# A change to a kernel

A Trainium2 kernel in Tile. Each change is traced through the code before it is run; then its result is given, and at the end why.

## The inputs

From the reference program:

~~~python
D_MODEL = 1024
BATCH = 1
SEQ = 1024
DEPTH = 2
GRID_W = 64
CTX_LEN = 256
HEAD_DIM = 64
ROPE_THETA = 10000.0
NORM_EPS = 1e-6
NEG_INF = -1e30
GLA_HEADS = 4
GLA_DK = 32
GLA_DV = 64
GLA_RANK = 16
GLA_NORMALIZER = 16.0
GLA_CHUNK = 64
GLA_W = GLA_HEADS * GLA_DV
SWA_HEADS = 8
SWA_KV_HEADS = 2
SWA_GROUP = SWA_HEADS // SWA_KV_HEADS
SWA_WINDOW = 128
SWA_BLOCK = 128
SWA_W = SWA_HEADS * HEAD_DIM
RWKV_HEADS = 4
RWKV_N = 64
RWKV_W = RWKV_HEADS * RWKV_N
RWKV_W_RANK = 64
RWKV_A_RANK = 64
RWKV_G_RANK = 128
RWKV_GN_EPS = 64e-5
MIX_W = GLA_W + SWA_W + RWKV_W
D_FF = -(-8 * D_MODEL // (3 * 256)) * 256
GLA_SIZES = (GLA_HEADS * GLA_DK, GLA_HEADS * GLA_DK, GLA_W, GLA_W, GLA_RANK, GLA_RANK)
SWA_SIZES = (SWA_W, SWA_KV_HEADS * HEAD_DIM, SWA_KV_HEADS * HEAD_DIM)
RWKV_SIZES = (RWKV_W, RWKV_W, RWKV_W, RWKV_W_RANK, RWKV_W_RANK, RWKV_A_RANK, RWKV_A_RANK, RWKV_G_RANK)
GLA_COLS = sum(GLA_SIZES)
SWA_COLS = sum(SWA_SIZES)
RWKV_COLS = sum(RWKV_SIZES)
def setup_inputs(seed: int = 0) -> dict:
    key = jax.random.key(seed)
    ks = iter(jax.random.split(key, 40))
    nrm = lambda shape, scale: scale * jax.random.normal(next(ks), shape, jnp.float32)
    L, D = DEPTH, D_MODEL
    shift_base = jnp.array([0.25, 0.5, 0.25], jnp.float32)[None, :, None]
    return {
        'x': nrm((BATCH, SEQ, D), 1.0),
        'c': nrm((BATCH, D), 1.0),
        'ctx': nrm((BATCH, CTX_LEN, D), 1.0),
        'c_ctx': nrm((D,), 1.0),
        'ada_w': nrm((L, D, 6 * D), 0.5 * D ** -0.5),
        'ada_b': nrm((L, 6 * D), 0.02),
        'norm_mix_g': 1.0 + nrm((L, D), 0.05),
        'norm_ffn_g': 1.0 + nrm((L, D), 0.05),
        'w_in': nrm((L, D, IN_COLS), D ** -0.5),
        'w_out': nrm((L, MIX_W, D), MIX_W ** -0.5),
        'gla_decay_w': nrm((L, 2, GLA_RANK, GLA_HEADS * GLA_DK), GLA_RANK ** -0.5),
        'gla_decay_b': nrm((L, 2, GLA_HEADS * GLA_DK), 0.1),
        'gla_norm_g': 1.0 + nrm((L, GLA_DV), 0.05),
        'swa_sink': nrm((L, SWA_HEADS), 0.5),
        'rwkv_shift_w': shift_base + nrm((L, 3, RWKV_COLS), 0.05),
        'rwkv_w0': -1.0 + nrm((L, 2, RWKV_W), 0.5),
        'rwkv_w2': nrm((L, 2, RWKV_W_RANK, RWKV_W), RWKV_W_RANK ** -0.5),
        'rwkv_a0': nrm((L, 2, RWKV_W), 0.1),
        'rwkv_a2': nrm((L, 2, RWKV_A_RANK, RWKV_W), RWKV_A_RANK ** -0.5),
        'rwkv_g2': nrm((L, RWKV_G_RANK, RWKV_W), RWKV_G_RANK ** -0.5),
        'rwkv_k_k': 0.85 + nrm((L, RWKV_W), 0.05),
        'rwkv_k_a': 1.0 + nrm((L, RWKV_W), 0.05),
        'rwkv_r_k': nrm((L, RWKV_HEADS, RWKV_N), 0.1),
        'rwkv_ln_g': 1.0 + nrm((L, RWKV_W), 0.05),
        'rwkv_ln_b': nrm((L, RWKV_W), 0.02),
        'ffn_w_gate': nrm((L, D, D_FF), D ** -0.5),
        'ffn_w_up': nrm((L, D, D_FF), D ** -0.5),
        'ffn_w_down': nrm((L, D_FF, D), D_FF ** -0.5),
        'final_norm_g': 1.0 + nrm((D,), 0.05),
    }
def setup_inputs(seed=0):
    import zlib
    import numpy as np
    out = dict(_drawn_inputs(seed))
    spreads = {}
    factors = {'norm_mix_g': 3.116,
     'gla_decay_b': 8.0,
     'gla_norm_g': 8.0,
     'swa_sink': 64.0,
     'rwkv_w2': 2.917,
     'rwkv_a0': 8.0,
     'rwkv_k_k': 53.413,
     'rwkv_k_a': 5.455,
     'rwkv_ln_g': 8.0,
     'rwkv_ln_b': 45.977,
     'norm_ffn_g': 6.187}
    for name, (base, spread) in spreads.items():
        noise = np.random.default_rng([zlib.crc32(name.encode()), seed]).standard_normal(out[name].shape)
        drawn = base * np.exp(spread * noise) if base else spread * noise
        out[name] = __import__('jax').numpy.asarray(drawn.astype(out[name].dtype))
    for name, factor in factors.items():
        out[name] = (out[name] * factor).astype(out[name].dtype)
    return out
~~~

## The kernel

This version passes the check below. Parts that the changes do not touch are left out, as marked.

~~~python
import math
from contextlib import ExitStack, nullcontext
import numpy as np
import concourse.bass as bass
import concourse.tile as tile
from concourse import mybir
from concourse._compat import with_exitstack
F32 = mybir.dt.float32
F32R = mybir.dt.float32r
U8 = mybir.dt.uint8
I32 = mybir.dt.int32
BF16 = mybir.dt.bfloat16
# ... lines 13 to 27 left out
P = 128
D = 1024
KD = 8
SEQ = 1024
CTX = 256
T = SEQ + CTX
# ... lines 34 to 39 left out
NC = T // 64
# ... lines 41 to 77 left out
def _constants():
# ... lines 79 to 81 left out
    scan = np.ones((128, 512), f)
    scan[:, ::64] = 0.0
# ... lines 84 to 90 left out
    lev = np.zeros((5, 128, 2, 4, 32), f)
    for l in range(1, 6):
        m = (s // 2 ** l == t // 2 ** l) * (s // 2 ** (l - 1) != t // 2 ** (l - 1))
        lev[l - 1, :, 0] = (m * (s < t))[:, None, :]
        lev[l - 1, :, 1] = (m * (s > t))[:, None, :]
    lev = np.ascontiguousarray(lev.transpose(1, 0, 2, 3, 4)).reshape(128, 5 * 256)
    eye32 = np.concatenate([np.eye(32, dtype=f)] * 4, 0)
# ... lines 98 to 102 left out
    cst = np.concatenate([eye, bd, scan, mgr.reshape(128, -1), eye32, swam.reshape(128, -1),
                          lev], 1)
# ... lines 105 to 109 left out
    rope = np.stack([np.cos(ang), np.sin(ang) * sign], 1).astype(f)
# ... lines 111 to 113 left out
for _n, _w in [("eye", 128), ("bd", 128), ("scan", 512), ("mgr", 256), ("eye32", 32),
               ("swam", 256), ("lev", 1280)]:
# ... lines 116 to 119 left out
def block_kernel(ctx: ExitStack, tc: tile.TileContext, a):
    nc = tc.nc
    V, S, G, SY = nc.vector, nc.scalar, nc.gpsimd, nc.sync
    class Tensor:
        t = 0.0
        def matmul(self, out, lhsT, rhs, **kw):
            n, k, m = math.prod(rhs.shape[1:]), lhsT.shape[0], math.prod(lhsT.shape[1:])
            if rhs.dtype == F32:
                self.t += n * 1.06 if k <= 32 else max(130.0 if m <= 64 else 215.0, n * 1.67)
            else:
                self.t += n / 2.4
            return nc.tensor.matmul(out, lhsT, rhs, **kw)
        def transpose(self, *args):
            self.t += 108.0
            return nc.tensor.transpose(*args)
    TE = Tensor()
    def pool_of(name, bufs=1, side="left", space=None):
# ... lines 137 to 152 left out
    eye, ones, bd = C("eye"), C("scan")[:, 1:2], C("bd")
# ... lines 154 to 163 left out
    Dall = [keep.tile([P, 4, NC], F32, name=f"Dall{l}") for l in range(DEPTH)]
# ... lines 165 to 169 left out
    SY.dma_start(cin, a["cc"])
    cs = keep.tile([P, KD, 2], F32, name="cs")
    S.activation(cs.rearrange("p k s -> p s k"), cin, AF.Silu)
    def wide(pool):
        c32 = pool.tile([P, KD, 32], F32, name="c32")
        G.memset(c32, 0.0)
        G.tensor_copy(c32[:, :, 0:2], cs)
# ... lines 177 to 180 left out
    def ada(l, r, pool, pp, tag, bufs, spool, pbufs=1, c32=None):
        ps = pp.tile([P, 512], F32, name="ps_ada", tag=tag, bufs=pbufs)
        for j in range(8) if c32 is None else ():
            acc = pool.tile([P, 2, 256], F32, name="acc_ada", bufs=1)
            for k in range(KD):
# ... lines 186 to 189 left out
                for s in range(2):
                    if k == 0:
                        S.mul(acc[:, s], w[:, 0], cs[:, k, s:s + 1])
                    else:
                        p = spool.tile([P, 512], F32, name="p_ada", tag="tmp", bufs=5)[:, 0:256]
                        S.mul(p, w[:, k % 2], cs[:, k, s:s + 1])
                        G.tensor_tensor(acc[:, s], acc[:, s], p, ALU.add)
# ... lines 197 to 215 left out
        for cb in range(4):
# ... lines 217 to 220 left out
            V.tensor_tensor(dst, src, b.unsqueeze(1).to_broadcast([P, 2, 4]), ALU.add)
        for w_, (sc, nm, rr) in enumerate(((8, "nmix", 0), (32, "nffn", 2))):
            if rr == r:
                g = par[:, l, PC[nm]:PC[nm] + KD]
                V.scalar_tensor_tensor(Am[:, l, w_], mods[:, l, :, sc:sc + KD], 1.0,
                                       g.unsqueeze(1).to_broadcast([P, 2, KD]), ALU.add, ALU.mult)
        yield
    class Norm:
        def __init__(self, x, pool, pp, tag, bufs=1, own=None, apart=False, direct=None):
            self.x, self.pool, self.pp, self.tag, self.bufs, self.own = x, pool, pp, tag, bufs, own or pool
            self.acc, self.apart, self.direct = {}, apart, direct
        def add(self, o, g0, n):
# ... lines 233 to 242 left out
            else:
                S.activation(sq[:, :n], self.x[:, o, g0:g0 + n], AF.Square)
                (G if 0 < o < 5 else V).tensor_tensor(self.acc[g0], self.acc[g0], sq[:, :n], ALU.add)
# ... lines 246 to 251 left out
        def rstd(self, g0, n):
# ... lines 253 to 260 left out
            rb = self.bank("ps_rb")
            for i in range(m):
                TE.matmul(rb[:, i * P:(i + 1) * P], r[:, i:i + 1].to_broadcast([P, P]), eye)
            return rb
        def modulated(self, l, w_, g0, n, h):
            rb = self.rstd(g0, n)
            s = 1 if g0 < CTX else 0
            for k in range(KD):
                t = self.pool.tile([P, 512], F32, name="nt", tag="tmp", bufs=5)
                B = mods[:, l, s, w_ * 24 + k:w_ * 24 + k + 1]
                V.scalar_tensor_tensor(t[:, :n], self.x[:, k, g0:g0 + n], Am[:, l, w_, s, k:k + 1], rb[:, :n],
                                       ALU.mult, ALU.mult)
                S.activation(h[:, k, 0, :n], t[:, :n], AF.Identity, bias=B)
                if k in MG[l, w_]:
                    S.activation(t[:, :n], t[:, :n], AF.Identity, bias=B)
                    G.tensor_tensor(h[:, k, 1, :n], t[:, :n], h[:, k, 0, :n].bitcast(F32), ALU.subtract)
# ... lines 277 to 280 left out
    def split(dst, src):
        S.copy(dst[:, 0], src)
        V.tensor_tensor(dst[:, 1], src, dst[:, 0].bitcast(F32), ALU.subtract)
    def weight(pool, src, bufs=3, raws=2, cut=0):
        raw = pool.tile([P, KD, P], F32, name="w_raw", bufs=raws)
        SY.dma_start(raw, src)
        hl = pool.tile([P, 2, KD, P], F32R, name="w_hl", bufs=bufs)
        for ks in (slice(0, cut), slice(cut, KD)) if cut else (slice(0, KD),):
# ... lines 289 to 310 left out
    d_ab = dram.tile([P, 4, NC, 4, 64], F32, name="d_ab")
# ... lines 312 to 316 left out
    d_gD = dram.tile([P, 2, NC], F32, name="d_gD")
# ... lines 318 to 323 left out
    def in_rwkv(l, h, wpool, pool, bpool, cpool, pp, beside, first):
# ... lines 325 to 328 left out
        H = [slice(0, 64), slice(64, 128)]
# ... lines 330 to 340 left out
        def conv(*names):
            hls, rws = [], []
            for nm in names:
                hls.append(first if nm == COLS[0] and first else weight(wpool, a["w_in"][l, COLS.index(nm)], 2, 1))
                rw = cpool.tile([P, T + 3], F32, name="rw", bufs=2)
                for z in (257, T + 2) if nm in lat_only else (0, 257, T + 2):
                    G.memset(rw[:, z:z + 1], 0.0)
                rws.append(rw)
            for g0, n in GROUPS if first is None else GROUPS[::-1]:
                for nm, hl, rw in zip(names, hls, rws):
# ... lines 351 to 356 left out
                    S.copy(rw[:, g0 + o:g0 + o + n], ps[:, :n])
# ... lines 358 to 369 left out
        def scan_inputs(j, o, t0, n, d):
# ... lines 371 to 377 left out
            for w_, (dst, nm, src) in enumerate(((z, "w0", "lw"), (ta, "a0", "la"))):
# ... lines 379 to 383 left out
            if d == 0:
                V.tensor_tensor_scan(bc[:, :n], C("scan")[:, :n], z[:, :n], 0.0, ALU.mult, ALU.add)
            else:
                V.tensor_tensor_scan(bc[:, :n][:, ::-1], C("scan")[:, :n], z[:, :n][:, ::-1], 0.0, ALU.mult, ALU.add)
            Ep = bpool.tile([P, 8, 65], F32, name="Ep", bufs=1)[:, :m]
            G.memset(Ep[:, :, 0:1] if d == 0 else Ep[:, :, 64:65], 1.0)
# ... lines 390 to 394 left out
            V.tensor_copy(Dall[l][:, u, c0:c0 + m].unsqueeze(2), Ep[:, :, 64:65] if d == 0 else Ep[:, :, 0:1])
            W = bpool.tile([P, 8, 4, 64], F32, name="W", bufs=2)[:, :m]
            G.tensor_tensor(W[:, :, 0, :], kk, ex, ALU.mult)
            if lat_only and t0 < CTX:
                G.memset(W[:, :, 1, :], 0.0)
# ... lines 400 to 405 left out
            G.tensor_tensor(W[:, :, 2, :], c3(z), k_, ALU.mult)
            SY.dma_start(d_ab[:, u, c0:c0 + m], W)
        conv(*COLS[:2])
        for nm in COLS[:9]:
# ... lines 410 to 414 left out
            elif nm == "lg":
# ... lines 416 to 418 left out
                for j in range(2):
                    for o, t0, n in out_pieces:
# ... lines 421 to 423 left out
                        S.copy(gt[:, :n], ps[:, :n])
# ... lines 425 to 458 left out
    def tokens_of(aux, tmp, y, t0, n, dst):
# ... lines 460 to 463 left out
        S.copy(vt[:, :n], pt[:, :n])
        SY.dma_start(dst[:, t0 // P:(t0 + n) // P, :], vt[:, :n].rearrange("p (i c) -> p i c", c=P))
    def in_rest(l, h, cols, wpool, pool, own, ypool, pp, spawn):
# ... lines 467 to 470 left out
        def drain(nm, g0, n, ps):
            y = ypool.tile([P, 512], F32, name="in", bufs=2) if nm in ("gl", "gq", "gk") else tmp("in")
            scale = {"gq": 32.0 ** -0.5, "sq": 0.125}.get(nm[:2])
            if scale is None:
                S.copy(y[:, :n], ps[:, :n])
# ... lines 476 to 493 left out
            else:
                if g0 >= CTX:
                    r0 = g0 - CTX
                    rp = ypool.tile([P, 2, 512], F32, name="rope", bufs=1)
# ... lines 498 to 502 left out
                    G.tensor_tensor(y, y, rp[:, 0, :], ALU.mult)
                    V.tensor_tensor(y, y, t1, ALU.add)
                hl_ = [pool.tile([P, 512], F32R, name="qk_hl", tag="tmp", bufs=5) for _ in range(2)]
                S.copy(hl_[0][:, :n], y[:, :n])
# ... lines 507 to 510 left out
        def in_gla_all():
            dw = own.tile([P, 2, P], F32, name="dw")
            SY.dma_start(dw, a["lora"][l, :, 1280:1536].rearrange("p (d n) -> p d n", d=2))
            for t0 in range(0, T, 256):
                yield from in_gla(l, t0, pool, own, pp, dw)
        for nm in cols:
            hl = weight(wpool, a["w_in"][l, COLS.index(nm)], 2, 1)
            for g0, n in GROUPS:
# ... lines 519 to 521 left out
                for k in range(KD):
                    for i, (wp, hp) in enumerate(PASSES):
# ... lines 524 to 529 left out
    def in_gla(l, t0, pool, own, pp, dw):
        n = 256
        tmp = lambda name: own.tile([P, n], F32, name="gl_" + name)
        gi = own.tile([P, 3, n], F32, name="gi")
# ... lines 534 to 537 left out
        for d in range(2):
# ... lines 539 to 546 left out
            sc = C("scan")[:, :n]
# ... lines 548 to 556 left out
            V.tensor_copy(dD.unsqueeze(2), c3(e)[:, :, end:end + 1])
            SY.dma_start(d_gD[:, d, t0 // 64:(t0 + n) // 64], dD)
            G.tensor_tensor(u, u, gi[:, 2, :], ALU.mult)
# ... lines 560 to 563 left out
            G.tensor_tensor(c3(z), c3(u), dD.unsqueeze(2).to_broadcast([P, n // 64, 64]), ALU.mult)
# ... lines 565 to 567 left out
    def known(at, keys):
        def when():
            ts = [at.get(k) for k in keys if k[1] >= 0]
            return None if None in ts else max(ts, default=0)
        return when
    class Weave:
# ... lines 574 to 576 left out
        def spawn(self, gen, rank=0, lead=0):
            self.jobs.append([rank, TE.t + lead, None, gen])
# ... lines 579 to 608 left out
    def column(mh, t):
        g0 = max(g for g in mh if g <= t * P)
        return mh[g0], slice(t * P - g0, t * P - g0 + P)
    def mixers(ctx_, l, t_first, ins, h, wpool, dpool):
# ... lines 613 to 616 left out
        with pool_of("dr") as ypool, pool_of("fin") as fpool, tc.tile_pool(name="mxp", bufs=1, space=PSUM, reuse_waits="tile") as pp:
            with pool_of("rw", side="right") as rpool, pool_of("gi", side="right") as ipool:
                scanned = rwkv_mixer(l, t_first, rpool, fpool, pp, w.spawn)
                def dense():
                    yield from in_rest(l, h, COLS[9:NCOL - HOLD], wpool, dpool, ipool, ypool, sgp[0], w.spawn)
                    yield scanned
                    yield from in_rest(l, h, COLS[NCOL - HOLD:], wpool, dpool, None, ypool, sgp[0], w.spawn)
# ... lines 624 to 632 left out
    HS = [(slice(h_ * 32, h_ * 32 + 32), slice(h_ * 64, h_ * 64 + 64)) for h_ in range(4)]
    def gla_states(d, t, kt, vt, St, gD, ps_of, into, n=2):
        out = []
        for i, c in enumerate(((0, 1) if d == 0 else (1, 0))[:n]):
            ps = ps_of("ps_gu")[:, 0:64]
            cs = slice(c * 64, c * 64 + 64)
            for hs, vs in HS:
                TE.matmul(ps[hs], kt[cs, hs], vt[cs, vs])
            new = into(i)
            V.scalar_tensor_tensor(new, St, gD[:, d, 2 * t + c:2 * t + c + 1], ps, ALU.mult, ALU.add)
            out.append(new)
            St = new
        return out
    def gla_backward(pool, keep_, ps_of, spawn):
        gD = keep_.tile([P, 2, NC], F32, name="gD")
# ... lines 648 to 650 left out
        def load(t):
            kt = pool.tile([P, P], F32, name="b_kt", bufs=2)
            SY.dma_start(kt, d_gk[:, t, 1])
            vt = pool.tile([P, 256], F32, name="b_vt", bufs=2)
            SY.dma_start(vt, d_gv[:, t])
            return kt, vt
        def gen():
            ahead = load(SIG[0])
            yield GB
            for i, t in enumerate(SIG):
                kt, vt = ahead
                if i + 1 < NT:
                    ahead = load(SIG[i + 1])
# ... lines 664 to 666 left out
        spawn(gen(), 8)
        return gD, Sb
    def gla_mixer(l, t_first, mh, back, pool, late, pp, spawn):
# ... lines 670 to 673 left out
        V.tensor_reduce(own, eye.rearrange("p (h j) -> p h j", h=4), AX.X, ALU.add)
        at = {}
        after = lambda *keys: known(at, keys)
        data = [{} for _ in range(NT)]
        def load(t, nm):
            shape, src = {"kt": ([P, P], d_gk[:, t, 0]), "vt": ([P, 256], d_gv[:, t]),
                          "qk": ([P, 4, P], d_g[:, :, t * P:(t + 1) * P]),
                          "gg": ([P, 2, P], d_gg[:, :, t * P:(t + 1) * P])}[nm]
            tl = pool.tile(shape, F32, name="g_" + nm, bufs=4 if nm == "vt" else 3)
            SY.dma_start(tl, src)
            return tl
        def load_all(t):
            data[t].update({nm: load(t, nm) for nm in (("kt", "vt", "qk") if t >= t_first else ("kt", "vt"))})
        def forward():
            St = pool.tile([P, 64], F32, name="Sz")
            G.memset(St, 0.0)
# ... lines 690 to 692 left out
            for t in range(NT):
                yield after(("o", t - 3))
# ... lines 695 to 698 left out
                if t >= t_first:
                    qk = b["qk"]
                    b["q"] = [pool.tile([P, 4, P], F32, name=f"qb{d}", bufs=3) for d in range(2)]
                    for d in range(2):
                        G.tensor_tensor(b["q"][d], qk[:, 2 * d, :].unsqueeze(1).to_broadcast([P, 4, P]),
                                        own.unsqueeze(2).to_broadcast([P, 4, P]), ALU.mult)
# ... lines 705 to 707 left out
                if t >= t_first:
                    yield 3500
                    pa = pp.tile([P, 2, 256], F32, name="ps_ga", tag="o", bufs=4)
                    at_s = [late.tile([P, 4, 64], F32, name=f"at{d}", bufs=3 - d) for d in range(2)]
                    for d in range(2):
                        pd = pa[:, d].rearrange("p (h n) -> p h n", h=4)
                        for c in range(2):
                            cs = slice(c * 64, c * 64 + 64)
                            TE.matmul(pd[cs], qk[:, 2 * d + 1, cs], b["q"][d][:, :, cs])
                    for d in range(2):
                        pd = pa[:, d].rearrange("p (h n) -> p h n", h=4)
                        V.tensor_tensor(at_s[d], pd, mgr[:, d:d + 1, 64:128].to_broadcast([P, 4, 64]), ALU.mult)
                    G.tensor_tensor(at_s[0], at_s[0], at_s[1], ALU.add)
                    b["at"] = at_s[0]
                at["o" if t < t_first else "f", t] = TE.t + 2800
                yield 1500
        def outputs():
            for t in range(t_first, NT):
                yield after(("f", t))
                b = data[t]
                vt, gg = b["vt"], load(t, "gg")
                po = one("ps_go")
                for c in range(2):
                    cs = slice(c * 64, c * 64 + 64)
                    for h_, (hs, vs) in enumerate(HS):
                        TE.matmul(po[cs, vs], b["q"][0][:, h_, cs], b["Sf"][c], start=(h_ == 0), stop=False,
                                  skip_group_check=True)
                        TE.matmul(po[cs, vs], b["q"][1][:, h_, cs], Sb[:, t, c], start=False, stop=False,
                                  skip_group_check=True)
                    for h_, (hs, vs) in enumerate(HS):
                        TE.matmul(po[cs, vs], b["at"][cs, h_, :], vt[cs, vs], start=False, stop=(h_ == 3),
                                  skip_group_check=True)
                at["o", t] = TE.t
                o = late.tile([P, 4, 64], F32, name="g_o", bufs=2)
                S.copy(o, po.rearrange("p (h v) -> p h v", h=4))
# ... lines 743 to 745 left out
                V.tensor_reduce(ss, sq, AX.X, ALU.add)
                V.tensor_scalar(ss, ss, 1.0 / 64, EPS, ALU.mult, ALU.add)
                rs = rsqrt(late, ss, "g_rs")
                V.tensor_tensor(o, o, rs.unsqueeze(2).to_broadcast([P, 4, 64]), ALU.mult)
                spawn(gated(t, o, gg), 2)
        def gated(t, o, gg):
# ... lines 752 to 756 left out
            m, cs = column(mh, t)
            S.copy(m[:, 0:2, 0, cs], gg)
            G.tensor_tensor(m[:, 0:2, 1, cs], gg, m[:, 0:2, 0, cs].bitcast(F32), ALU.subtract)
        for rank, gen in enumerate((outputs(), forward())):
            spawn(gen, 3 + rank)
    def swa_load(l, t_first, pool, dpool):
# ... lines 763 to 768 left out
        for i, m in ((0, 4), (4, 4), (8, 2)):
            raw = dpool.tile([P, 4, P], F32, name="sv_raw", tag="tmp", bufs=5)[:, :m]
            SY.dma_start(raw, d_sv[:, i:i + m])
            for kv in range(2):
                src, dst = raw[:, :, kv * 64:kv * 64 + 64], sv[:, kv, i:i + m]
                S.copy(dst[:, :, 0], src)
# ... lines 775 to 782 left out
        def load(b):
            bs = slice(b * P, b * P + P)
            q = pool.tile([P, 2, 4, P], F32R, name="q", bufs=2)
            for o in (0, 64):
                for kv in range(2):
                    SY.dma_start(q[o:o + 64, kv].bitcast(F32), d_q[0][kv * 64:kv * 64 + 64, :, bs])
            ql = pool.tile([P, 4, P], F32R, name="ql", bufs=2)
            SY.dma_start(ql.bitcast(F32), d_q[1][:, :, bs])
            qs[b] = q, ql
        load(t_first)
        return kf, sv, mb, eb, qs, load
    def swa_mixer(l, t_first, mh, loaded, pools, pp, spawn):
        early, pool, late = pools
        kf, sv, mb, eb, qs, load = loaded
        sink = par[:, l, PC["sink"]:PC["sink"] + 8]
        at = {}
        after = lambda *keys: known(at, keys)
# ... lines 800 to 802 left out
        def soft():
            yield 1000
            for i, (b, kv, j) in enumerate(items):
                yield after(("e", i - 2), ("w", i - PR))
                if kv == j == 0 and b + 1 < NT:
                    load(b + 1)
                keys = keys_of(b)
                nk = len(keys)
                (q, ql), own = qs[b], slice(kv * 64, kv * 64 + 64)
# ... lines 812 to 825 left out
                for c, t in enumerate(keys):
# ... lines 827 to 834 left out
                V.tensor_reduce(m_, psf[:, :nk * P], AX.X, ALU.max)
# ... lines 836 to 838 left out
                if kv == 1 and j == 3:
                    G.tensor_tensor(mx[:, 2], sink, mx[:, 0], ALU.add)
                    S.activation(mx[:, 2], mx[:, 2], AF.Exp)
                    G.tensor_tensor(mx[:, 1], mx[:, 1], mx[:, 2], ALU.add)
                    V.reciprocal(mx[:, 3], mx[:, 1])
                prs[i] = pr
                at["e", i] = TE.t + 2500
                at["p", i] = TE.t + 4500
        def turn():
            for i, (b, kv, j) in enumerate(items):
                yield after(("p", i), ("v", i - 4 * PT - j + 3 if j == 0 else -1))
                nk = len(keys_of(b))
                if j == 0:
                    pTs[b, kv] = pool.tile([P, 2, 5, 4, P], F32R, name="pT", bufs=PT)
                pT = pTs[b, kv]
                n_ = min(4, nk)
                pt = pp.tile([P, 4, P], F32, name="ps_st", tag="t", bufs=3)
                for c in range(n_):
                    TE.transpose(pt[:, c, :], prs[i][:, c, :], eye)
                split(pT[:, :, 0:n_, j, :], pt[:, :n_, :])
                if nk == 5 and j == 3:
                    yield 300
                    pt = pp.tile([P, 4, P], F32, name="ps_st", tag="t", bufs=3)
                    for c in range(4):
                        TE.transpose(pt[:, c, :], prs[i - 3 + c][:, 4, :], eye)
                    split(pT[:, :, 4], pt)
                at["t", i] = TE.t + 1800
                if j == 3:
                    for c in range(4):
                        at["w", i - c] = TE.t
        def values():
            o_ = None
            for i, (b, kv, j) in enumerate(items):
                if j < 3:
                    continue
                yield after(("t", i))
                keys, pT = keys_of(b), pTs[b, kv]
                po = pp.tile([P, 4, P], F32, name="ps_so", tag="o", bufs=1)
                for c, t in enumerate(keys):
                    TE.matmul(po, sv[:, kv, t].rearrange("p a n -> p (a n)"), pT[:, 0, c], start=(c == 0), stop=False,
                              skip_group_check=True)
                    TE.matmul(po[0:64], sv[:, kv, t, 0], pT[:, 1, c], start=False, stop=(c == len(keys) - 1),
                              skip_group_check=True)
                at["v", i] = TE.t
                if kv == 0:
                    o_ = late.tile([P, 4, P], F32, name="ot", bufs=2)
                    ol = late.tile([P, 4, P], F32, name="ol")
                rows = slice(kv * 64, kv * 64 + 64)
                S.copy(ol[rows], po[64:128])
                S.copy(o_[rows], po[0:64])
                if kv == 1:
                    G.tensor_tensor(o_, o_, ol, ALU.add)
                    pt = pp.tile([P, 4, P], F32, name="ps_rt", tag="t", bufs=3)
                    TE.transpose(pt[0:8, 0, :], mxs[b][:, 3], eye)
                    rt = late.tile([8, P], F32, name="rt", bufs=1)
                    S.copy(rt, pt[0:8, 0, :])
                    yield 800
                    rb = pp.tile([P, 4, P], F32, name="ps_rb", tag="t", bufs=3)
                    for h_ in range(8):
                        TE.matmul(rb[h_ // 4 * 64:h_ // 4 * 64 + 64, h_ % 4, :],
                                  eye[0:8, h_:h_ + 1].to_broadcast([8, 64]), rt)
                    V.tensor_tensor(o_, o_, rb, ALU.mult)
                    m, cs = column(mh, b)
                    S.copy(m[:, 2:6, 0, cs], o_)
                    G.tensor_tensor(m[:, 2:6, 1, cs], o_, m[:, 2:6, 0, cs].bitcast(F32), ALU.subtract)
        for rank, gen in enumerate((values(), turn())):
            spawn(gen, rank)
        spawn(soft(), 6)
        return mxs, after
    def rwkv_mixer(l, t_first, pool, fpool, pp, spawn):
        new = lambda shape, name: pp.tile(shape, F32, name=name, tag="g", bufs=3)
        sc_ = lambda name: pp.tile([P, 4, P], F32, name=name, tag="sc", bufs=2)
# ... lines 911 to 928 stand in the diff
        f2 = lambda ap: ap.rearrange("p u n -> p (u n)")
        at = {}
        after = lambda *keys: known(at, keys)
        batch = [{} for _ in range(NC + 1)]
        def gram(AK, w_, dst):
            ps = new([P, 4, P], "ps_g")
            for u in range(4):
                for hs in H:
# ... lines 937 to 956 stand in the diff
            for d in range(2):
                SY.dma_start(AK[:, 2 * d:2 * d + 2], d_ab[:, 2 * d:2 * d + 2, cc[d]])
            Dt = pool.tile([P, 4], F32, name="Dt", bufs=4)
            for d in range(2):
# ... lines 961 to 994 stand in the diff
                    src = d_v[c % 2 * 64:c % 2 * 64 + 64, c // 2, :]
                    SY.dma_start(VU[0:64, d * 256:(d + 1) * 256], src)
                    s4 = src.rearrange("s (q h n) -> s q h n", q=2, h=2)
                    for hp in range(2):
                        SY.dma_start(vb[H[hp], 2 * d:2 * d + 2, H[hp]], s4[:, :, hp, :])
# ... lines 1000 to 1042 stand in the diff
                tmp = pool.tile([P, 4, 64], F32, name="tmp", bufs=2)
                for hs in H:
                    G.tensor_tensor(tmp[hs], SBD[hs, :, hs], Dt[hs].unsqueeze(2).to_broadcast([64, 4, 64]),
                                    ALU.mult)
                pr_ = sc_("ps_r")
                for u in range(4):
                    TE.matmul(pr_[:, u, :], MP[:, u, :], vb[:, u, :], start=(u == 0), stop=False,
                              skip_group_check=True)
                for u in range(4):
                    TE.matmul(pr_[:, u, :], AK[:, u, 0:2, :].rearrange("p s n -> p (s n)"), SBD[:, u, :],
                              start=False, stop=False, skip_group_check=True)
                V.tensor_copy(R[H[0], :, H[0]], pr_[H[0], :, H[0]])
                S.copy(R[H[1], :, H[1]], pr_[H[0], :, H[1]])
                yield 1200
                for u in range(4):
                    TE.matmul(pr_[H[0], u, :], X[:, u, :], R[:, u, :], skip_group_check=True)
                V.tensor_copy(VU[H[1], :], f2(pr_[H[0]]))
                for hs in H:
                    S.copy(U[hs, :, hs], pr_[H[0], :, hs])
                yield 1500
                ps = sc_("ps_s")
                for u in range(4):
                    TE.matmul(ps[:, u, :], KT[:, u, :], VU[:, u * P:(u + 1) * P])
                for hs in H:
                    V.tensor_tensor(SBD[hs, :, hs], ps[hs, :, hs], tmp[hs], ALU.add)
                at["s", i] = TE.t + 1100
                for u in range(4):
                    TE.matmul(pr_[H[1], u, :], LQ[:, u, 64:128], U[:, u, :], start=False, stop=(u == 3),
                              skip_group_check=True)
                for d in range(2):
                    c = cc[d]
                    if c >= 2 * t_first:
                        o, po = ow[H[c % 2], c // 2, :], f2(pr_[H[1], 2 * d:2 * d + 2, :])
                        if c in done[1 - d]:
                            V.tensor_tensor(o, po, o, ALU.add)
                        else:
                            S.copy(o, po)
                    done[d].add(c)
        def finish(t):
            bg = fpool.tile([P, 4, P], F32, name="bg", bufs=1)
            SY.dma_start(bg, d_bg[:, :, t * P:(t + 1) * P])
            o = ow[:, t, :].rearrange("p (h v) -> p h v", h=4)
            st = fpool.tile([P, 4, 6], F32, name="st", bufs=2)
            ag = fpool.tile([P, 4, 2], F32, name="ag", bufs=2)
            for h_ in range(4):
                V.bn_stats(st[:, h_, :], o[:, h_, :])
                V.bn_aggr(ag[:, h_, :], st[:, h_, :])
            va = fpool.tile([P, 4], F32, name="va", bufs=2)
            V.tensor_scalar(va.unsqueeze(2), ag[:, :, 1:2], GN_EPS, None, ALU.add)
            rs = rsqrt(fpool, va, "rw_rs")
            y = fpool.tile([P, 4, 64], F32, name="fy")
            for h_ in range(4):
                V.tensor_scalar(y[:, h_, :], o[:, h_, :], ag[:, h_, 0:1], rs[:, h_:h_ + 1], ALU.subtract, ALU.mult)
            yield 9000
            pt = new([P, 2, P], "ps_f")
            for j in range(2):
                TE.transpose(pt[:, j, :], y[:, 2 * j:2 * j + 2, :].rearrange("p h v -> p (h v)"), eye)
            z = fpool.tile([P, 2, P], F32, name="z")
            for j in range(2):
                S.activation(z[:, j, :], pt[:, j, :], AF.Identity, bias=pc(l, "lnb", j), scale=pc(l, "lng", j))
            G.tensor_tensor(z, z, bg[:, 0:2, :], ALU.add)
            G.tensor_tensor(z, z, bg[:, 2:4, :], ALU.mult)
            SY.dma_start(d_mix[l][:, 6:8, t * P:(t + 1) * P], z)
        def finish_all():
            last = sorted((max(2 * t + 1, SIGC.index(2 * t), SIGC.index(2 * t + 1)), t) for t in range(t_first, NT))
# ... lines 1108 to 1114 stand in the diff
        raw = wpool.tile([P, KD, P], F32, name="w_raw", bufs=2)
        SY.dma_start(raw, a["w_out"][l, o])
        hl = (hpool or wpool).tile([P, 2, 6, P], F32R, name="w_hl", bufs=2)
        split(hl, raw[:, 2:8])
        return raw, hl
    def out_start(l, t_first, mh, wpool, groups, first, sums, after):
        for i, (g0, n) in enumerate(groups):
            yield after(("p", 8 * i + 7))
            raw = wpool.tile([P, 2, 512], F32, name="w_raw", bufs=2)
            G.tensor_copy(raw[:, 0, 0:1], sums[t_first + i][:, 3, 0:1])
            SY.dma_start(raw[:, :, :n], d_mix[l][:, 6:8, g0:g0 + n])
            for k in range(2):
                split(mh[g0][:, 6 + k], raw[:, k, :n])
        for o in range(2):
            yield OS2
            first.append(out_weight(l, o, wpool))
    def out_first(l, x, mh, first, wpool, w2, pp, groups):
        t0, src = groups[0][0], a["xT"] if l == 0 else d_x
        for o in range(KD - OT):
            for j in range(XA + 1) if o == 0 else (o + XA,):
                if j < KD:
                    if o > 0:
                        G.tensor_copy(x[:, j, t0:t0 + 1], x[:, o - 1, t0:t0 + 1])
                    SY.dma_start(x[:, j, t0:T], src[:, j, t0:T])
            if o == KD - OT - 1:
                for j in range(o + XA + 1, KD):
                    G.tensor_copy(x[:, j, t0:t0 + 1], x[:, o - 1, t0:t0 + 1])
                    SY.dma_start(x[:, j, t0:T], src[:, j, t0:T])
            raw, hl = first[o] if o < 2 else out_weight(l, o, wpool)
            split(w2[:, o], raw[:, 0:2])
            for g0, n in groups:
                s = 1 if g0 < CTX else 0
                ps = pp.tile([P, 512], F32, name="ps_o", bufs=4)
                i = 0
                for k in (6, 7, 2, 3, 4, 5):
                    for wp, mp in PASSES:
                        TE.matmul(ps[:, :n], hl[:, wp, k - 2, :], mh[g0][:, k, mp, :], start=(i == 0), stop=(i == 17))
                        i += 1
                        yield 0
                V.scalar_tensor_tensor(x[:, o, g0:g0 + n], ps[:, :n], mods[:, l, s, 16 + o:17 + o],
                                       x[:, o, g0:g0 + n], ALU.mult, ALU.add)
    def out_tail(l, w2, wpool, hpool):
        hls = {}
        for o in range(KD - OT, KD):
            raw, hls[o] = out_weight(l, o, wpool, hpool)
            split(w2[:, o], raw[:, 0:2])
        return hls
    def out_second(l, x, norm, mh, w2, hls, pp, groups):
        for g0, n in groups:
            s = 1 if g0 < CTX else 0
            for o in range(KD):
                ps = pp.tile([P, 512], F32, name="ps_o", tag="gu", bufs=4)
                wh = [(lambda p_, k=k: hls[o][:, p_, k - 2, :], lambda p_, k=k: mh[g0][:, k, p_, :])
                      for k in (6, 7, 2, 3, 4, 5) if o in hls]
                product(ps, n, wh + [(lambda p_, k=k: w2[:, o, p_, k, :], lambda p_, k=k: mh[g0][:, k, p_, :])
                                     for k in range(2)])
                V.scalar_tensor_tensor(x[:, o, g0:g0 + n], ps[:, :n], mods[:, l, s, 16 + o:17 + o],
                                       x[:, o, g0:g0 + n], ALU.mult, ALU.add)
                norm.add(o, g0, n)
    def ffn(l, x, n1, n2, act, wpool, extra, dpool, pool, pp, groups, ends, beside, then):
        count = 0
        def weight_(src, cut=0):
            nonlocal count
# ... lines 1178 to 1184 left out
        for f0 in range(0, NF, NH):
            gts, wd = [], []
            for f in range(f0, f0 + NH):
# ... lines 1188 to 1198 left out
                for i, (g0, n) in enumerate(groups):
# ... lines 1200 to 1206 left out
                    S.copy(gt[:, 0, g0:g0 + n], sg[:, :n])
# ... lines 1208 to 1237 left out
    def start_mixers(l, t_first, e1, h, wpool, dpool, pools, first=None):
        pp = psum_of(f"sg{l}")[0]
        cpool, px, ex = pools
        def rest_ada(bpool):
            if l == 0:
                c32 = wide(bpool)
                for r in (1, 2):
                    yield from ada(0, r, bpool, pp, "d", 3, dpool, 2, c32)
# ... lines 1246 to 1253 left out
    with ExitStack() as e1:
# ... lines 1255 to 1257 left out
        with pool_of("x0", side="right") as xpool, pool_of("ad0", side="right") as apool, \
                tc.tile_pool(name="st0", bufs=1, space=PSUM, reuse_waits="tile") as pp:
# ... lines 1260 to 1271 left out
    for l in range(DEPTH):
# ... lines 1273 to 1276 left out
        with ExitStack() as e1:
# ... lines 1278 to 1282 left out
            with pool_of("swb", side="right") as early, pool_of("swa", side="right") as pool, \
                    pool_of("swl", side="right") as late, \
                    tc.tile_pool(name="swp", bufs=1, space=PSUM, reuse_waits="tile") as pp:
# ... lines 1286 to 1294 left out
            with pool_of(f"x{l + 1}", side="right") as xpool:
# ... lines 1296 to 1298 left out
                with pool_of("gla", side="right") as pool, \
                        pool_of("gll", side="right") as late, \
                        tc.tile_pool(name="glp", bufs=1, space=PSUM, reuse_waits="tile") as pp:
# ... lines 1302 to 1312 left out
                with tc.tile_pool(name="fn", bufs=1, space=PSUM, reuse_waits="tile") as pn:
                    ef = ExitStack()
                    pp = ef.enter_context(tc.tile_pool(name="fp", bufs=1, space=PSUM, side="right", reuse_waits="tile"))
# ... lines 1316 to 1318 left out
                    with pool_of("fg", side="right") as pool:
                        n2 = Norm(x, dpool, pn, "n", 2, npool, 2, 256 if last else None)
                        def later_ada():
                            if l + 1 < DEPTH:
                                for r in range(3):
                                    yield from ada(l + 1, r, pool, pn, "n", 2, dpool, 2)
                        ends = [(768, 512)] + ([(512, 256), (256, 256)] if last else [(256, 512), (0, 256)])
                        h = {}
                        def then(g0, n):
# ... lines 1328 to 1330 left out
                            rb = n2.rstd(g0, n)
                            rs = dpool.tile([P, 512], F32, name="rs", tag="tmp", bufs=5)[:, :n]
                            S.copy(rs, rb[:, :n])
                            xs = x[:, :, g0:g0 + n]
                            for k in range(KD):
                                S.activation(xs[:, k], xs[:, k], AF.Copy, scale=pc(0, "fin", k))
                                (G if k in PO[g0] else V).tensor_tensor(xs[:, k], xs[:, k], rs, ALU.mult)
# ... lines 1338 to 1352 left out
def _arrays(inputs):
# ... lines 1354 to 1358 left out
    out["cc"] = A(np.stack([f["c"][0], f["c_ctx"]], 0).reshape(2, KD, P).transpose(2, 0, 1))
# ... lines 1360 to 1388 left out
    for l in range(L):
        for d in range(2):
            rows = slice(d * 64, d * 64 + 64)
# ... lines 1392 to 1398 left out
def kernel(**inputs):
    import concourse.bacc as _bacc
    from concourse.bass_utils import run_bass_kernel_spmd as _run
# ... lines 1402 to 1411 left out
~~~

## The check

Each version is built for the chip and then run in the instruction-level simulator with its race detector on. The run must end, and the outputs must be finite and agree with the reference within bounds. A version can fail by a data race, a semaphore race, a deadlock, NaN or inf, wrong values, a read of memory that it has not written, or a refusal by the build. The simulator fills memory that was never written with NaN and refuses most reads of bytes that still belong to an earlier tile. Tile gives a tile its slot at its first write; tiles of one tag take their slots in the order in which the code first writes them, while other ready work may be reordered; a deadlock over slots is found when the kernel is built.

## Change 1, to the kernel above

~~~diff
--- before.py
+++ after.py
@@ -911,18 +911,18 @@
         H = [slice(0, 64), slice(64, 128)]
         mgr = load_const(pool, "mgr").rearrange("p (d n) -> p d n", d=2)
         eye32 = load_const(pool, "eye32")
-        lev = pool.tile([P, 5, 128], U8, name="lev")
+        lev = pool.tile([P, 5, 2, 128], U8, name="lev")
         for i in range(5):
-            lf = pool.tile([P, 2, 64], F32, name="lf")
+            lf = pool.tile([P, 2, 64], F32, name="lf", tag="ld")
             o = CO["lev"][0] + i * 256
             SY.dma_start(lf, a["cst"][:, o:o + 256].rearrange("p (d n) -> p d n", d=2)[:, :, 0:64])
-            V.tensor_copy(lev[:, i, :], lf.rearrange("p d n -> p (d n)"))
+            V.tensor_copy(lev[:, i], lf.rearrange("p d n -> p (d n)").unsqueeze(1).to_broadcast([P, 2, 128]))
         SBD = pool.tile([P, 4, P], F32, name="SBD")
         V.memset(SBD, 0.0)
         R = pool.tile([P, 4, P], F32, name="Rbd")
         U = pool.tile([P, 4, P], F32, name="Ubd")
         Vbd = [pool.tile([P, 4, P], F32, name=f"Vbd{i}") for i in range(2)]
-        XF = [pool.tile([P, 4, 64], F32, name=f"XF{i}") for i in range(2)]
+        XF = [pool.tile([P, 2, 4, 64], F32, name=f"XF{i}") for i in range(2)]
         for t_ in (R, U, *Vbd, *XF):
             G.memset(t_, 0.0)
         done = [set(), set()]
@@ -937,20 +937,23 @@
                     TE.matmul(ps[hs, u, :], AK[hs, u, w_, :], AK[hs, u, 0:2, :].rearrange("p s n -> p (s n)"))
             V.tensor_tensor(dst.rearrange("p (d q) n -> p d q n", d=2), ps.rearrange("p (d q) n -> p d q n", d=2),
                             mgr.unsqueeze(2).to_broadcast([P, 2, 2, P]), ALU.mult)
-        blocks = [(u, slice(r, r + 32), slice(r % 64, r % 64 + 32)) for u in range(4) for r in (0, 32, 64, 96)]
+        blocks = [(c, u, slice(r, r + 32), slice(r % 64, r % 64 + 32))
+                  for c in range(2) for u in range(4) for r in (0, 32, 64, 96)]
+        f3 = lambda ap: ap.rearrange("p c u n -> p (c u n)")
+        lv_ = lambda lv: lev[:, lv - 1].rearrange("p c n -> p (c n)")
         def level(lv, LQ, X, XT):
-            py = new([P, 4, 32], "ps_y")
-            for u, rs, cs in blocks:
-                TE.matmul(py[rs, u, :], LQ[rs, u, cs], XT[rs, u, :])
-            y = pool.tile([P, 4, 32], F32, name="y", bufs=4)
+            py = new([P, 2, 4, 32], "ps_y")
+            for c, u, rs, cs in blocks:
+                TE.matmul(py[rs, c, u, :], LQ[rs, c, u, cs], XT[rs, c, u, :])
+            y = pool.tile([P, 2, 4, 32], F32, name="y", bufs=2)
             S.copy(y, py)
-            yield 1000
-            pz = new([P, 4, 32], "ps_w")
-            for u, rs, cs in blocks:
-                TE.matmul(pz[rs, u, :], y[rs, u, :], X[rs, u, :])
-            V.copy_predicated(f2(X), lev[:, lv - 1, :], f2(pz))
-            V.transpose(f2(XT), f2(X))
             yield 1200
+            pz = new([P, 2, 4, 32], "ps_w")
+            for c, u, rs, cs in blocks:
+                TE.matmul(pz[rs, c, u, :], y[rs, c, u, :], X[rs, c, u, :])
+            V.copy_predicated(f3(X), lv_(lv), f3(pz))
+            V.transpose(f3(XT), f3(X))
+            yield 1500
         def load(i):
             b, cc = batch[i], (i, SIGC[i])
             AK = pool.tile([P, 4, 4, 64], F32, name="AK", bufs=4)
@@ -961,34 +964,65 @@
                 G.tensor_copy(Dt[:, 2 * d:2 * d + 2].unsqueeze(2), Dall[l][:, 2 * d:2 * d + 2, cc[d]:cc[d] + 1])
             b.update(cc=cc, AK=AK, Dt=Dt)
         def prep_a():
-            load(0)
-            for i in range(NC):
-                yield after(("s", i - 3))
-                b = batch[i]
-                if i + 1 < NC:
-                    load(i + 1)
-                AK = b["AK"]
-                X = pool.tile([P, 4, 32], F32, name="X", bufs=2)
-                XT = pool.tile([P, 4, 32], F32, name="XT", bufs=2)
-                G.tensor_copy(X, eye32.unsqueeze(1).to_broadcast([P, 4, 32]))
-                LQ = pool.tile([P, 4, P], F32, name="LQ", bufs=3)
-                gram(AK, 3, LQ)
-                ld = pool.tile([P, 4, 32], F32, name="ld")
+            for m in range(NC // 2):
+                yield after(("s", 2 * m - 3))
+                load(2 * m)
+                load(2 * m + 1)
+                two = [batch[2 * m + c] for c in range(2)]
+                yield 3000
+                X = pool.tile([P, 2, 4, 32], F32, name="X")
+                XT = pool.tile([P, 2, 4, 32], F32, name="XT")
+                G.tensor_copy(f3(X).rearrange("p (u n) -> p u n", n=32), eye32.unsqueeze(1).to_broadcast([P, 8, 32]))
+                LQ = pool.tile([P, 2, 4, P], F32, name="LQ", bufs=2)
+                for c, b in enumerate(two):
+                    gram(b["AK"], 3, LQ[:, c])
+                ld = pool.tile([P, 2, 4, 32], F32, name="ld", tag="ld")
                 for r in range(0, 128, 32):
-                    S.copy(ld[r:r + 32], LQ[r:r + 32, :, r % 64:r % 64 + 32])
-                V.copy_predicated(f2(X), lev[:, 0, :], f2(ld))
-                V.transpose(f2(XT), f2(X))
-                yield 3400
+                    S.copy(ld[r:r + 32], LQ[r:r + 32, :, :, r % 64:r % 64 + 32])
+                V.copy_predicated(f3(X), lv_(1), f3(ld))
+                V.transpose(f3(XT), f3(X))
+                yield 3800
                 for lv in range(2, 4):
                     yield from level(lv, LQ, X, XT)
-                b.update(LQ=LQ, X=X, XT=XT)
-                at["a", i] = TE.t + 900
+                for b in two:
+                    b.update(LQ=LQ, X=X, XT=XT)
+                at["a", m] = TE.t + 900
         def prep_b():
+            for m in range(NC // 2):
+                yield after(("a", m), ("s", 2 * m - 3))
+                LQ, X, XT = (batch[2 * m][n] for n in ("LQ", "X", "XT"))
+                for lv in range(4, 6):
+                    yield from level(lv, LQ, X, XT)
+                xf = XF[m % 2]
+                for r in (0, 32, 64, 96):
+                    (S.copy if r < 64 else G.tensor_copy)(xf[r:r + 32, :, :, r % 64:r % 64 + 32], X[r:r + 32])
+                ab = [(h, c, v, d) for c in range(2) for v in range(2) for d in range(2) for h in (0, 64)]
+                py = new([P, 2, 2, 32], "ps_y6")
+                for h, c, v, d in ab:
+                    ra, rb = (h, h + 32) if d == 0 else (h + 32, h)
+                    TE.matmul(py[rb:rb + 32, c, v, :], LQ[ra:ra + 32, c, 2 * d + v, rb % 64:rb % 64 + 32],
+                              XT[ra:ra + 32, c, 2 * d + v, :])
+                y = pool.tile([P, 2, 2, 32], F32, name="y6")
+                S.copy(y, py)
+                yield 1000
+                pz = new([P, 2, 2, 32], "ps_w6")
+                for h, c, v, d in ab:
+                    ra, rb = (h, h + 32) if d == 0 else (h + 32, h)
+                    TE.matmul(pz[ra:ra + 32, c, v, :], y[rb:rb + 32, c, v, :], X[rb:rb + 32, c, 2 * d + v, :])
+                for h in (0, 64):
+                    for d in range(2):
+                        ra, rb = (h, h + 32) if d == 0 else (h + 32, h)
+                        (V.tensor_copy if d == 0 else S.copy)(
+                            xf[ra:ra + 32, :, 2 * d:2 * d + 2, rb % 64:rb % 64 + 32], pz[ra:ra + 32])
+                for c in range(2):
+                    batch[2 * m + c].update(X=xf[:, c], LQ=LQ[:, c])
+                    at["x", 2 * m + c] = TE.t + 1000
+        def prep_c():
             for i in range(NC):
-                yield after(("a", i), ("s", i - 2))
+                yield after(("a", i // 2), ("s", i - 2))
                 b = batch[i]
-                cc, Dt, AK, LQ, X, XT = (b[n] for n in ("cc", "Dt", "AK", "LQ", "X", "XT"))
-                VU = pool.tile([P, 512], F32, name="VU", bufs=3)
+                cc, Dt, AK = (b[n] for n in ("cc", "Dt", "AK"))
+                VU = pool.tile([P, 512], F32, name="VU", bufs=2)
                 vb = Vbd[i % 2]
                 for d in range(2):
                     c = cc[d]
@@ -1000,43 +1034,20 @@
                 Ke = pool.tile([P, 4, P], F32, name="Ke")
                 G.tensor_tensor(Ke, AK[:, :, 2:4, :].rearrange("p u w n -> p u (w n)"),
                                 Dt.unsqueeze(2).to_broadcast([P, 4, P]), ALU.mult)
-                yield from level(4, LQ, X, XT)
                 MP = pool.tile([P, 4, P], F32, name="MP", bufs=2)
                 gram(AK, 2, MP)
-                yield 0
-                yield from level(5, LQ, X, XT)
-                xf = XF[i % 2]
-                for r in (0, 32, 64, 96):
-                    (S.copy if r < 64 else G.tensor_copy)(xf[r:r + 32, :, r % 64:r % 64 + 32], X[r:r + 32])
-                ab = [(h, v, d) for v in range(2) for d in range(2) for h in (0, 64)]
-                py = new([P, 2, 32], "ps_y6")
-                for h, v, d in ab:
-                    ra, rb = (h, h + 32) if d == 0 else (h + 32, h)
-                    TE.matmul(py[rb:rb + 32, v, :], LQ[ra:ra + 32, 2 * d + v, rb % 64:rb % 64 + 32],
-                              XT[ra:ra + 32, 2 * d + v, :])
-                y = pool.tile([P, 2, 32], F32, name="y6")
-                S.copy(y, py)
+                yield 1000
                 pt = new([P, 4, P], "ps_kt")
                 for u in range(4):
                     TE.transpose(pt[:, u, :], Ke[:, u, :], eye)
                 KT = pool.tile([P, 4, P], F32, name="KT", bufs=2)
                 S.copy(KT, pt)
-                yield 300
-                pz = new([P, 2, 32], "ps_w6")
-                for h, v, d in ab:
-                    ra, rb = (h, h + 32) if d == 0 else (h + 32, h)
-                    TE.matmul(pz[ra:ra + 32, v, :], y[rb:rb + 32, v, :], X[rb:rb + 32, 2 * d + v, :])
-                for h in (0, 64):
-                    for d in range(2):
-                        ra, rb = (h, h + 32) if d == 0 else (h + 32, h)
-                        (V.tensor_copy if d == 0 else S.copy)(
-                            xf[ra:ra + 32, 2 * d:2 * d + 2, rb % 64:rb % 64 + 32], pz[ra:ra + 32])
-                b.update(VU=VU, vb=vb, KT=KT, MP=MP, X=xf)
-                at["b", i] = TE.t + 900
+                b.update(VU=VU, vb=vb, KT=KT, MP=MP)
+                at["c", i] = TE.t + 1000
         ow = fpool.tile([P, NT, 256], F32, name="ow")
         def scan():
             for i in range(NC):
-                yield after(("b", i), ("s", i - 1))
+                yield after(("x", i), ("c", i), ("s", i - 1))
                 b = batch[i]
                 cc, Dt, AK, KT, LQ, MP, X, VU, vb = (
                     b[n] for n in ("cc", "Dt", "AK", "KT", "LQ", "MP", "X", "VU", "vb"))
@@ -1108,7 +1119,7 @@
             for i, t in last:
                 yield after(("s", i))
                 yield from finish(t)
-        for rank, gen in enumerate((scan(), prep_b(), prep_a(), finish_all())):
+        for rank, gen in ((0, scan()), (1, prep_c()), (2, prep_b()), (2.5, prep_a()), (3, finish_all())):
             spawn(gen, rank, LEAD[l])
         return after(("s", NC - 1))
     def out_weight(l, o, wpool, hpool=None):
~~~

### Trace

1. The diff, hunk by hunk.
 - `lev` goes from [P,5,128] to [P,5,2,128] U8. `lf` joins tag "ld". `XF` becomes [P,2,4,64], two tiles.
 - `blocks` gains index c, and `f3` and `lv_` are new. `level` works on [P,2,4,32] tiles, with `y` at bufs=2 and yields of 1200 and 1500.
 - `prep_a` runs over m in pairs: `X` and `XT` drop from bufs=2 to one slot, `LQ` is [P,2,4,P] with bufs=2, and `ld` takes tag "ld".
 - `prep_b` does levels 4, 5 and 6 for a pair. `prep_c` is new: VU (bufs 3 to 2), Vbd, Ke, MP, KT.
 - `scan` waits on "x", "c" and "s". Ranks become scan 0, prep_c 1, prep_b 2, prep_a 2.5, finish_all 3.

2. Shapes and banks. `py` and `pz` hold 2·4·32 = 256 fp32, 1 KiB, inside one 2 KiB bank. `f3(X)` is [P,256], and `lv_(lv)` flattens [P,2,128] to [P,256], so mask, data and destination agree. The u,n order of 4·32 = 128 is what one copy of the mask covers, and the broadcast supplies the second copy. `f3(X).rearrange("p (u n) -> p u n", n=32)` gives [P,8,32], matching `eye32`. `V.transpose` works in 32×32 blocks, and 256 is 8 blocks. These shapes close.

3. Are the level-6 indices complete? `ab` has 2·2·2·2 = 16 entries. For d=0, h=0, `py` rows 32:64 are written; d=1 writes rows 0:32; h=64 fills the other two quadrants. All four quadrants for each c,v are therefore written before `S.copy(y, py)`. `pz` rows ra:ra+32 likewise cover all rows. The copy into `xf[ra.., :, 2d:2d+2, ...]` is [32,2,2,32] against `pz[ra..]` [32,2,2,32]. The quadrants never copied stay zero from `G.memset(t_, 0.0)`. Closed.

4. Does each name reach scan? `load` sets cc, AK, Dt; `prep_b` sets X=xf[:,c] and LQ=LQ[:,c]; `prep_c` sets VU, vb, KT, MP. Scan waits for both keys. `prep_b` fetches `batch[2*m]`'s pair tiles before replacing them. Closed.

5. Space in the printed parts, per partition: LQ 6 KiB to 8 KiB, XF 2 KiB to 4 KiB, VU 6 KiB to 4 KiB, X and XT 2 KiB before and after, y 2 KiB before and after, lev +640 B, y6 +256 B. lf and ld now share 1 KiB, as before together. Net growth is about 2.9 KiB. The pool total is left out, so no sum can be formed.

6. Slots that rotate with scan. Prep_a trip m waits on s(2m-3). AK and Dt have four slots: trip m=2 loads batches 4 and 5 over 0 and 1 after s(1). LQ, two slots: pair 2 replaces pair 0 after s(1). VU, KT and MP, two slots: `prep_c` i=2 waits on s(0). Vbd[i % 2] carries the same gate. XF[m % 2]: pair 2 waits on s(1). Each gate makes the old tile's last access precede the new one in the code. Closed for these.

7. X and XT have one slot. Which wait puts `prep_b` trip m before `prep_a` trip m+1? Prep_a m=0 waits on key -3 and m=1 on key -1; `known` ignores negative keys, so both are free. Prep_a 1 can therefore run straight after prep_a 0. X of pair 0 is still to be read by prep_b 0: levels 4 and 5, `xf` copies, `py6` reading XT, `pz6` reading X. No key orders the two; only the yields do.

8. Does the pacing save it? Let TE.t = 0 at the end of prep_a 0, with a(0) at 900. By the `matmul` model, a block of 32 rows with n=32 costs 34 ns, so 32 of them about 1.1 µs. A gram is 8 matmuls of about 214 ns, 1.7 µs. From 0.9 µs prep_b 0 needs at least 1.1+1.2+1.1+1.5 per level, twice, then 0.27+1.0 before `pz6`: not before about 12 µs with nothing else running. Prep_a 1 yields 3000, then writes X and traces two grams (3.4 µs), yields 3800, and reaches level 2 at about 10.2 µs.

9. Other jobs shift both. Prep_c 0 and 1, rank 1, put in two grams; prep_a 1 may then start its X write near 7.3 and finish the grams at 10.7, resuming at 14.5. Prep_b 0 resumes at 10.7, traces level 5 until about 14.1, and reaches `py6` at about 15.6 and `pz6` after 16.8. Even if level 5's first half were already traced when prep_a's grams began, prep_b would still need 1.1+1.5+0.27+1.0 = 3.87 µs against a yield of 3.8. The level-2 `py` of pair 1 is thus traced before the last reads of X and XT of pair 0. Weave's own resume rule is left out; these figures take a yield as a delay on TE.t.

10. What does that crossing do? The `G.tensor_copy` that first writes X of pair 1 needs the only X slot, released after every access to pair 0's X, `pz6` included. Level-2 `py` of pair 1 reads XT of pair 1, which `V.transpose` produces from that X, so `py` cannot be first written until the slot is free. `py` comes from `new`, tag "g", bufs=3, and so do `py6` and `pz6` of pair 0, traced later. First writes within a tag follow code order, so `py6` and `pz6` must wait for `py`. The cycle: X(1) waits on `pz6`(0), `pz6`(0) on `py`(1) through tag "g", `py`(1) on X(1). Reordering ready work cannot help, as none of these is ready.

11. Is the `ld` tag a second cycle? The five `lf` are consumed at once by `V.tensor_copy`, and each `ld` by its `copy_predicated`. Pair 1's `ld` waits only for pair 0's, whose reader is already traced. Not a separate cycle.

12. Could the old code meet the same thing? It had two slots for X and XT, so prep_a 2 was the first to need pair-less tile 0, after all of prep_a 1's 3400 and two levels. That distance is now one trip.

13. Forecast: the operand and index changes hold. The single-slot `X` and `XT` are guarded only by yields too short for prep_b, and the shared PSUM tag closes a slot cycle that the build should find first. The remaining doubt is the unseen Weave pacing.

Verdict before the run: it deadlocks (chance of passing: 22 in 100).

### Result

The version deadlocked.

~~~text
DeadlockException: Deadlock detected!
Tile rope_3375 (needed by I-3376, InstDMACopy from kernel.py::498) is waiting for a slot of tag 'rope' (without tag= or offset=, a tile's tag is its name) of pool 'dr' (bufs=1); all of that tag's slots are held by rope_3105.
Tile X_2617 (needed by I-2619, InstTensorCopy from kernel.py::975) is waiting for a slot of tag 'X' (without tag= or offset=, a tile's tag is its name) of pool 'rw' (bufs=1); all of that tag's slots are held by X_2220.
Tile Dt_3227 (needed by I-3228, InstTensorCopy from kernel.py::964) is waiting for a slot of tag 'Dt' (without tag= or offset=, a tile's tag is its name) of pool 'rw' (bufs=4); all of that tag's slots are held by Dt_2202, Dt_2469, Dt_2475, Dt_3221.
Tile VU_3077 (needed by I-3078, InstDMACopy from kernel.py::1030) is waiting for a slot of tag 'VU' (without tag= or offset=, a tile's tag is its name) of pool 'rw' (bufs=2); all of that tag's slots are held by VU_2483, VU_2550.
Tile gi_3172 (needed by I-3173, InstDMACopy from kernel.py::536) is waiting for a slot of tag 'gi' (without tag= or offset=, a tile's tag is its name) of pool 'gi' (bufs=1); all of that tag's slots are held by gi_2666.
Tile AK_3218 (needed by I-3219, InstDMACopy from kernel.py::961) is waiting for a slot of tag 'AK' (without tag= or offset=, a tile's tag is its name) of pool 'rw' (bufs=4); all of that tag's slots are held by AK_2193, AK_2199, AK_2466, AK_2472.
Tile bg_4097 (needed by I-4098, InstDMACopy from kernel.py::1094) is waiting for a slot of tag 'bg' (without tag= or offset=, a tile's tag is its name) of pool 'fin' (bufs=1); all of that tag's slots are held by bg_3914.
Tile Ke_3148 (needed by I-3149, InstTensorTensor from kernel.py::1035) is waiting for a slot of tag 'Ke' (without tag= or offset=, a tile's tag is its name) of pool 'rw' (bufs=1); all of that tag's slots are held by Ke_3084.
[cut]
~~~

## Trying a fix

Steps 7 and 10 found it: `X_2617`, first written by I-2619 at line 975, needs the one slot of tag 'X' that `X_2220` holds. `prep_a` needs a key that `prep_b` sets after its last read of the previous pair. The message is cut.

~~~diff
--- before.py
+++ after.py
@@ -971,4 +971,5 @@
                 two = [batch[2 * m + c] for c in range(2)]
                 yield 3000
+                yield after(("x", 2 * m - 1))
                 X = pool.tile([P, 2, 4, 32], F32, name="X")
                 XT = pool.tile([P, 2, 4, 32], F32, name="XT")
~~~

Key x(2m-1) is set after `pz6` and the `xf` copies of pair m-1, so every read of its `X` and `XT` is traced before pair m writes them. Pair 0 gets a negative key, which is ignored, and `prep_b` needs nothing from the next pair, so no circular wait between jobs arises. Space stays unchanged. The remaining risk is the shifted interleaving with left-out jobs, whose rope and gi lines are likely consequences but might hide another fault. Chance of passing: 77 in 100.

The patched version passed the check.

The run confirms that the gate removes the deadlock and that no further fault shows; the patched version was not run on a chip. The patch cures the fault for the check. The single slots already keep the writes of a pair's `X` and `XT`, and so its levels, behind the last reads of the previous pair. What the gate holds back beyond that is the tracing of `prep_a`'s two grams and its `ld` copies, which do not need `X`. Two slots each for `X` and `XT`, 2 KiB more per partition, are another place, untested. The forecast's reading of the rope and gi lines rested on left-out lines.

## Why change 1 failed

The rule comes from the statement of Tile under The check: tiles of one tag are first written in code order. When one generator allocates a single slot and another reads it last, the next tile may be traced before that last read. This deadlocks when the last read also waits on work behind the new tile, as through the first-write order of a shared tag. A key, or a chain of keys, from the last read to the next allocation rules it out. In the earlier kernel `X` and `XT` had bufs=2, and `prep_a` was gated only by a scan key three batches back. The second slot and the yields protected those lines, not a key from `prep_b`.

On a chip. The build stops while the instructions are being ordered, so no program exists and nothing reaches a chip.

The trace in hindsight. The verdict before the run was right. Steps 7 and 10 decided it: the missing key between `prep_b` m and `prep_a` m+1, then the cycle through X and tag "g". Step 5 holds: LQ +2, XF +2, VU -2 KiB, lev +640 B and y6 +256 B give 2.875 KiB. Step 8 has one false number, which step 9 repeats: `ab` has 16 entries, as step 3 counts, so the `py6` matmuls cost 16 times 34 ns, about 0.54 µs and not 0.27. Step 9's 3.87 µs is then about 4.14 µs, which only widens the gap to the yield of 3.8. Steps 8 and 9 also rested on the left-out Weave rule and on guessed timings. The message shows the wait for X, and the pass of the patched version, which adds only the missing key, bears out that the crossing was the fault. No printed line of the message names a "g" tile, so that link stays likely.

To carry over. When a change cuts a tile's slots to one while one generator allocates it and another reads it last, check for a key, direct or through other jobs, from that last read to the next allocation. Yields do not supply it. Where none exists, check whether anything the last read needs, such as a tile of a shared PSUM tag, waits behind the new tile.
